# A change to a kernel

A Trainium2 kernel in Tile. Each change is traced through the code before it is run; then its result is given, and at the end why.

## The inputs

From the reference program:

~~~python
D_MODEL = 1024
BATCH = 1
SEQ = 512
DEPTH = 2
HEAD_DIM = 64
N_HEADS_A = 8
N_HEADS_B = 8
N_KV_HEADS_B = 2
DILATED_BRANCHES = ((128, 1), (512, 4), (2048, 16))
WINDOW_B = 128
REL_BUCKETS = 32
REL_MAX_DIST = 1024
N_REL_HEADS = N_HEADS_A + N_HEADS_B
D_ATTN_IN = (3 * N_HEADS_A + N_HEADS_B + 2 * N_KV_HEADS_B) * HEAD_DIM
D_ATTN_OUT = (N_HEADS_A + N_HEADS_B) * HEAD_DIM
RWKV_HEAD = 64
RWKV_HEADS = D_MODEL // RWKV_HEAD
DECAY_LORA = 64
AAA_LORA = 64
GATE_LORA = 128
D_FF = 4 * D_MODEL
N_ATTN_LAYERS = (DEPTH + 1) // 2
N_RWKV_LAYERS = DEPTH // 2
NORM_EPS = 1e-6
GN_EPS = 64e-5
NEG_INF = -1e30
F32 = jnp.float32
DEPTH_2 = 1
PLE_DIM = 256
S5_WIDTH = 512
S5_GROUP = 16
S5_GROUPS = S5_WIDTH // S5_GROUP
S5_STATE = 64
S5_DT_MIN = 1e-3
S5_DT_MAX = 1e-1
LRU_WIDTH = 1280
LRU_HEADS = 10
LRU_HEAD_DIM = LRU_WIDTH // LRU_HEADS
LRU_C = 8.0
CONV_WIDTH = 4
IN_COLS = 2 * S5_WIDTH + 2 * LRU_WIDTH + 2 * D_MODEL
_drawn_inputs = setup_inputs
def setup_inputs(seed=0):
    out = dict(first_inputs(seed))
    for name, value in second_inputs(seed + 1).items():
        if name != "x":
            out[name + "_2"] = value
    return out
def setup_inputs(seed=0):
    import zlib
    import numpy as np
    out = dict(_drawn_inputs(seed))
    spreads = {}
    factors = {'attn_sink': 8.0,
     'rk_gn_b': 4.613,
     'rk_w1': 5.709,
     'rk_w2': 6.013,
     's5_a_re_2': 64.0,
     's5_a_im_2': 37.576,
     's5_log_dt_2': 45.056,
     's5_b_re_2': 52.864,
     's5_b_im_2': 54.632,
     's5_c_re_2': 52.768,
     's5_c_im_2': 51.952,
     'conv_b_2': 5.697,
     'lru_b_a_2': 44.761,
     'lru_b_x_2': 8.0,
     'g_post_2': 2.849}
    for name, (base, spread) in spreads.items():
        noise = np.random.default_rng([zlib.crc32(name.encode()), seed]).standard_normal(out[name].shape)
        drawn = base * np.exp(spread * noise) if base else spread * noise
        out[name] = __import__('jax').numpy.asarray(drawn.astype(out[name].dtype))
    for name, factor in factors.items():
        out[name] = (out[name] * factor).astype(out[name].dtype)
    return out
~~~

## The kernel

This version passes the check below. Parts that the changes do not touch are left out, as marked.

~~~python
import math
from contextlib import ExitStack
import numpy as np
import concourse.bass as bass
import concourse.tile as tile
from concourse import mybir
from concourse._compat import with_exitstack
from concourse.masks import make_identity
F32 = mybir.dt.float32
F32R = mybir.dt.float32r
AF = mybir.ActivationFunctionType
ALU = mybir.AluOpType
AX = mybir.AxisListType
PSUM = bass.MemoryType.PSUM
S = 512
D = 1024
NT = 4
KD = 8
class Net:
# ... lines 20 to 28 left out
    def weave(self, streams, slow=1.0):
# ... lines 30 to 109 left out
    def pool(self, ctx, name, bufs=1, **k):
        return ctx.enter_context(self.tc.tile_pool(name=name, bufs=bufs, reuse_waits="tile", **k))
    def weights(self, ctx, raw=3, hl=5):
        self.wraw = self.pool(ctx, "wraw", raw)
        self.whl = self.pool(ctx, "whl", hl)
# ... lines 115 to 121 left out
    def chunk(self, *srcs):
# ... lines 123 to 125 left out
        raw = self.wraw.tile([128, 1024], F32, name="raw", tag="raw")
        hi = self.whl.tile([128, 1024], F32R, name="whi", tag="whi")
        lo = self.whl.tile([128, 1024], F32R, name="wlo", tag="wlo")
# ... lines 129 to 150 left out
    def new_ut(self, name="ut"):
        hi = self.ut.tile([128, KD, S], F32R, name=name + "h", tag=name + "h")
        lo = self.ut.tile([128, KD, S], F32R, name=name + "l", tag=name + "l")
# ... lines 154 to 165 left out
    def norm_T(self, h, g_ap):
        gb = self.bcast(g_ap)
        hi, lo = self.new_ut()
        def tile(i):
            u = self.nrm.tile([128, D], F32, name="u", tag="u")
            r = self.rstd(h[i])
            self.nc.vector.scalar_tensor_tensor(out=u, in0=h[i], scalar=r, in1=gb, op0=ALU.mult, op1=ALU.mult)
            self.transpose_split(u, i, hi, lo)
# ... lines 174 to 179 left out
    def mm3(self, out, lhs, rhs, start, stop):
        mm = self.nc.tensor.matmul
        mm(out, lhsT=lhs[0], rhs=rhs[0], start=start, stop=False)
        mm(out, lhsT=lhs[0], rhs=rhs[1], start=False, stop=False)
        mm(out, lhsT=lhs[1], rhs=rhs[0], start=False, stop=stop)
    def bank(self):
        return self.ps.tile([128, 512], F32, name="mm", tag="mm")
# ... lines 187 to 193 left out
    def mlp(self, h, g_pre, w1, w2, g_post, side=None):
        nc, tc = self.nc, self.tc
        G = 4
# ... lines 197 to 203 left out
        with ExitStack() as c0:
# ... lines 205 to 219 left out
            def down(g, ch):
                ws = [self.chunk(w2[g * 1024 + j * 256:g * 1024 + (j + 1) * 256, ch * 512:(ch + 1) * 512]
# ... lines 222 to 262 left out
    def proj_tm_parts(self, w, c0, u, evac, nk=KD):
        ws = [self.chunk(w[j * 256:(j + 1) * 256, c0:c0 + 512].rearrange("(k p) c -> p k c", p=128))
# ... lines 265 to 273 left out
    def attention(self, h, g_pre, w_in, sink, w_out, rel_table, onehot, biasc, scratch, g_post):
# ... lines 275 to 277 left out
        with ExitStack() as c:
            at, sp, small, po = self.pool(c, "at"), self.pool(c, "sp", 2), self.pool(c, "small", 4), self.pool(c, "po", space=PSUM)
# ... lines 280 to 296 left out
            V, A, G = nc.vector, nc.scalar, nc.gpsimd
            PE, AC, DV, PO = "PE", "Activation", "DVE", "Pool"
            cols = lambda w, c0: w[:, c0:c0 + 128].rearrange("(k p) c -> p k c", p=128)
            rows = lambda w, j, c0: w[j * 256:(j + 1) * 256, c0:c0 + 512].rearrange("(k p) c -> p k c", p=128)
# ... lines 301 to 307 left out
            done, heard = [0] * 8, [0] * 16
# ... lines 309 to 316 left out
            def prepare():
# ... lines 318 to 320 left out
                        raws[n] = self.wraw.tile([128, 1024], F32, name="raw", tag="raw")
# ... lines 322 to 324 left out
                for n in range(4, len(order)):
                    yield lambda: held["w"] >= n - 4
                    load(n + 2)
                    hi = self.whl.tile([128, 1024], F32R, name="whi", tag="whi")
                    lo = self.whl.tile([128, 1024], F32R, name="wlo", tag="wlo")
# ... lines 330 to 334 left out
            def biases():
                for c, e in ((c, e) for c in range(8) for e in range(2)):
                    yield lambda: 2 * c + e < 3 or heard[2 * c + e - 3] == NT
                    lo, n = (384, 896) if c < 4 else (128, 384)
# ... lines 339 to 352 left out
            def heads_k(p):
                t = at.tile([128, 2, 2, S], F32R, name="ks", tag="ks", bufs=3)
                half = [slice(0, 64), slice(64, 128)]
                for y in range(2):
                    for e in range(2):
                        yield AC, p
                        A.activation(out=t[half[y], e, 0], in_=p[half[e]], func=AF.Copy)
# ... lines 360 to 364 left out
            def project():
                def bank():
                    held["mm"] += 1
                    return self.bank()
                def product(n):
                    yield lambda: n in wt and held["mm"] < 2
                    p = bank()
                    for k in range(KD):
                        if k % 2 == 0:
                            yield PE, *wt[n], p
                        self.mm3(p, (wt[n][0][:, k, :], wt[n][1][:, k, :]), (u[0][:, k, :], u[1][:, k, :]), k == 0, k == KD - 1)
                    held["w"] += 1
                    return p
                def values(i):
                    yield lambda: held["mm"] < 2 and 5 in wt
                    p = bank()
                    t = slice(i * 128, (i + 1) * 128)
                    for k in range(KD):
                        wh, wl = wt[2 + k // 2]
                        if k % 2 == 0:
                            yield PE, wh, p
                        self.mm3(p, (u[0][:, k, t], u[1][:, k, t]), (wh[:, k % 2, :], wl[:, k % 2, :]), k == 0, k == KD - 1)
                    if i % 2 == 0:
                        va.append(sp.tile([128, 2, 512], F32, name="va", tag="va", bufs=2))
                    vs[i] = va[-1][:, i % 2]
                    yield AC, p
                    A.activation(out=vs[i], in_=p, func=AF.Copy)
                    held["mm"] -= 1
# ... lines 393 to 399 left out
                yield from heads_q(0, ps[0])
                ks[0] = yield from heads_k(ps[1])
                held["mm"] -= 2
                for i in range(NT):
                    yield from values(i)
                held["w"] += 4
                n = 6
                for c in range(1, 8):
                    if c == 4:
                        p = yield from product(n)
                        yield lambda: done[1] == 4
                        kv = yield from heads_k(p)
                        held["mm"] -= 1
                        p = yield from product(n + 1)
                        vt = self.nrm.tile([128, D], F32, name="gbt", tag="gbt")[:, 0:S]
                        yield AC, p
                        A.activation(out=vt, in_=p, func=AF.Copy)
# ... lines 417 to 423 left out
                        vb = at.tile([128, NT, 128], F32, name="vb")
                        yield AC, pt
                        A.activation(out=vb, in_=pt, func=AF.Copy)
                        held["pt"] -= 1
                        n += 2
                    p = yield from product(n)
                    n += 1
                    if c < 4:
                        pk = yield from product(n)
                    yield lambda: c < 3 or done[c - 3] == 4
                    yield from heads_q(c, p)
                    held["mm"] -= 1
                    if c < 4:
                        p = pk
                        ks[c] = yield from heads_k(p)
# ... lines 439 to 442 left out
                yield lambda: n + 3 in wt and held["close"] == 7 and held["mm"] == 0
                po_ = [bank() for _ in range(2)]
                for k in range(8):
                    if k == 7:
                        yield lambda: held["close"] == 8
                    for i in range(2):
# ... lines 449 to 451 left out
                        self.mm3(po_[i], (oT[k][:, 0, t], oT[k][:, 1, t]), (wh[:, k % 2, :], wl[:, k % 2, :]), k == 0, k == 7)
                wt["out"] = [wt[n + j] for j in range(4)], po_
            def unit(s):
                for m in range(s, 32, UNITS):
# ... lines 456 to 461 left out
                    if c not in acc:
                        acc[c] = [small.tile([128, NT, 2], F32, name=nm, tag=nm, bufs=2) for nm in ("mn", "den")] + [
                            po.tile([128, S], F32, name="pv", tag="pv", bufs=2)]
# ... lines 465 to 475 left out
                    for e in range(2):
                        yield DV, ps[e], tts[c, e]
                        if e == 0:
                            pr2 = (self.nrm.tile([128, D], F32, name="u", tag="u") if s else
                                   sp.tile([128, D], F32, name="pr", tag="pr", bufs=1))
# ... lines 481 to 487 left out
                    for e in range(2):
                        yield AC, prs[e]
                        A.activation(out=prs[e][:, :n], in_=prs[e][:, :n], func=AF.Exp, scale=-1.0, bias=mn[:, i, e:e + 1],
                                     accum_out=den[:, i, e:e + 1])
                    for e in range(2):
# ... lines 493 to 503 left out
                        else:
                            yield AC, pt
                            A.activation(out=x[:, :j1 - j0], in_=pt[:, :j1 - j0], func=AF.Copy)
# ... lines 507 to 513 left out
                    done[c] += 1
            def close():
                for c in range(8):
                    yield lambda: done[c] == 4
                    mn, den, pv = acc[c]
                    if c > 3:
                        es = small.tile([128, NT, 2], F32, name="es", tag="es", bufs=2)
                        yield DV, mn
                        V.tensor_tensor(out=es, in0=mn, in1=sk[:, 2 * c - 8:2 * c - 6].unsqueeze(1).to_broadcast([128, NT, 2]),
                                        op=ALU.add)
                        yield AC, es
                        A.activation(out=es, in_=es, func=AF.Exp)
                        yield DV, es, den
                        V.tensor_tensor(out=den, in0=den, in1=es, op=ALU.add)
                    yield DV, den
                    V.reciprocal(out=den, in_=den)
                    oo = self.nrm.tile([128, D], F32, name="gbt", tag="gbt")
                    rb, ot = oo[:, 0:S].rearrange("p (i e d) -> p i e d", i=NT, e=2), oo[:, S:D]
                    yield DV, den
                    V.tensor_copy(out=rb, in_=den.unsqueeze(3).to_broadcast([128, NT, 2, 64]))
                    yield lambda: held["pt"] < 2
                    held["pt"] += 1
                    yield PE, rb
                    pt = self.pt.tile([128, S], F32, name="ptr", tag="ptr")
                    for i in range(NT):
                        nc.tensor.matmul(pt[:, i * 128:(i + 1) * 128], lhsT=rb[:, i].rearrange("p e d -> p (e d)"), rhs=self.ident,
                                         start=True, stop=True)
                    yield AC, pt
                    A.activation(out=ot, in_=pt, func=AF.Copy)
                    held["pt"] -= 1
                    yield DV, ot, pv
                    of = oo[:, 0:S]
                    V.tensor_tensor(out=of.rearrange("p (i t) -> p i t", t=128), in0=backwards(pv), in1=backwards(ot), op=ALU.mult)
                    t = oT[c] = at.tile([128, 2, S], F32R, name=f"oT{c}", tag="qs", bufs=3) if c == 7 else \
                        sp.tile([128, 2, S], F32R, name=f"oT{c}", tag="va" if c > 4 else f"oT{c}", bufs=2 if c > 4 else 1)
                    yield AC, of
                    yield from split(t[:, 0], t[:, 1], of)
                    held["close"] += 1
            self.weave([(close(), 0.0)] + [(unit(s), 0.1) for s in range(UNITS)] + [(biases(), 0.0), (prepare(), 0.3), (project(), 0.0)])
            outs = [at.tile([128, 2, D], F32, name="ao", tag="ks", bufs=3) for _ in range(2)]
            outs = [x[:, i] for x in outs for i in range(2)]
            for ch in range(2):
                ws, ps = wt["out"] if ch == 0 else ([self.chunk(rows(w_out, j, 512)) for j in range(4)], [])
                for i in range(NT):
# ... lines 558 to 560 left out
                    else:
                        p = self.bank()
                        for k in range(8):
                            wh, wl = ws[k // 2]
                            self.mm3(p, (oT[k][:, 0, t], oT[k][:, 1, t]), (wh[:, k % 2, :], wl[:, k % 2, :]), k == 0, k == 7)
# ... lines 566 to 590 left out
    def sincos_small(self, pool, th, n, tag):
# ... lines 592 to 598 left out
        c1 = 6.28125
        c2 = float(np.float32(2 * np.pi - c1).view(np.uint32) & np.uint32(0xfffff000)) if False else 0.0019350051879882812
        c3 = 2 * np.pi - c1 - c2
        v.scalar_tensor_tensor(out=r, in0=k, scalar=-c1, in1=th, op0=ALU.mult, op1=ALU.add)
# ... lines 603 to 625 left out
    def cmul_parts(self, eng, pool, ore, oim, ar, ai, br, bi, shape, tag, neg_im=False, tags=None):
# ... lines 627 to 631 left out
        eng.tensor_tensor(out=t2, in0=ar, in1=bi, op=ALU.mult)
        yield
        eng.tensor_tensor(out=ore, in0=ar, in1=br, op=ALU.mult)
# ... lines 635 to 643 left out
    def s5_prep(self, keep, a_re, a_im, log_dt, b_re, b_im, c_re, c_im, s5_d, conv_w, conv_b, b_a, b_x, lam, ks_d, es_d, cs_d):
        nc, tc = self.nc, self.tc
        V, G = nc.vector, nc.gpsimd
        TT = lambda e, o, a, b, op: e.tensor_tensor(out=o, in0=a, in1=b, op=op)
        STT = lambda e, o, a, s, b, o0, o1: e.scalar_tensor_tensor(out=o, in0=a, scalar=s, in1=b, op0=o0, op1=o1)
        TS = lambda e, o, a, s1, s2, o0, o1: e.tensor_scalar(out=o, in0=a, scalar1=s1, scalar2=s2, op0=o0, op1=o1)
        M, AD, SU = ALU.mult, ALU.add, ALU.subtract
        k = {}
        with tc.tile_pool(name="s5e", bufs=1) as s5e:
# ... lines 653 to 655 left out
            for nm, ap, n in (("d", s5_d, 4), ("cw", conv_w, 40), ("cb", conv_b, 10), ("ba", b_a, 10), ("bx", b_x, 10),
# ... lines 657 to 711 left out
            for j in range(2, 9):
                self.cmul(V, s5e, pwr[:, :, j], pwi[:, :, j], pwr[:, :, j - 1], pwi[:, :, j - 1], pwr[:, :, 1],
                          pwi[:, :, 1], [16], "cm")
# ... lines 715 to 727 left out
            TT(V, zi, t1, t2, SU)
# ... lines 729 to 734 left out
            for j in range(8):
                a, b = s5e.tile([128, 16], F32, name=f"pha{j}"), s5e.tile([128, 16], F32, name=f"phb{j}")
                self.cmul(V, s5e, a, b, pr[-1][0], pr[-1][1], pr[-1][0], pr[-1][1], [16], "cm")
# ... lines 738 to 761 left out
            self.cmul(V, s5e, bbr, bbi, bb[0], bb[1], zr.unsqueeze(2).to_broadcast([128, 16, 16]),
                      zi.unsqueeze(2).to_broadcast([128, 16, 16]), [16, 16], "cm", tags=("tA", "tB"))
# ... lines 764 to 775 left out
            for j in range(4):
                for hp in range(2):
# ... lines 778 to 783 left out
                    self.cmul(V, s5e, wn[0], wn[1], b(pwr[:, pr_, 0:8], 3, 8), b(pwi[:, pr_, 0:8], 3, 8), b(bbr[:, pr_], 2, 8),
                              b(bbi[:, pr_], 2, 8), [2, 8, 16], "cw", tags=("tA", "tB"))
# ... lines 786 to 803 left out
    def block2(self, h_src, kp, p, g_pre, w_in, w_glu, w_bs, w_a, w_x, w_bl, w_out, g_post, w_ple, w_gate,
               us_d, ks_d, ys_d, es_d, cs_d, h, before, out):
        nc, tc = self.nc, self.tc
        V, G, A = nc.vector, nc.gpsimd, nc.scalar
        TT = lambda e, o, a, b, op: e.tensor_tensor(out=o, in0=a, in1=b, op=op)
# ... lines 809 to 811 left out
        M, AD, SU = ALU.mult, ALU.add, ALU.subtract
        PE, AC, DV, PO = "PE", "Activation", "DVE", "Pool"
# ... lines 814 to 818 left out
        def w_of(n):
            c = dict(s=0, h=512, x=1024, g=2304)[order[n][0]] + order[n][1] * 128
# ... lines 821 to 827 left out
        before.close()
        with ExitStack() as c0:
            yp = self.pool(c0, "yp")
# ... lines 831 to 835 left out
            with ExitStack() as c2:
# ... lines 837 to 840 left out
                got, cnt = {}, dict(w=0)
                did = set()
                def prepare():
                    raws = {}
                    def load(n):
                        if n < len(order):
                            raws[n] = self.wraw.tile([128, 1024], F32, name="raw", tag="raw")
# ... lines 848 to 850 left out
                    for n in range(4, len(order)):
                        yield lambda: cnt["w"] >= n - 4
                        load(n + 2)
                        hi = self.whl.tile([128, 1024], F32R, name="whi", tag="whi")
                        lo = self.whl.tile([128, 1024], F32R, name="wlo", tag="wlo")
                        yield AC, raws[n]
                        ACT(hi, raws[n], AF.Copy)
                        yield DV, hi
                        TT(V, lo, raws[n], hi.bitcast(F32), SU)
                        wt[n] = [t.rearrange("p (a b) -> p a b", b=128) for t in (hi, lo)]
                def project():
# ... lines 862 to 866 left out
                    for n, (kind, k) in enumerate(order):
# ... lines 868 to 870 left out
                        else:
# ... lines 872 to 875 left out
                            for kk in range(KD):
                                self.mm3(pm, (wh[:, kk, :], wl[:, kk, :]), (u[0][:, kk, :], u[1][:, kk, :]), kk == 0, kk == KD - 1)
# ... lines 878 to 886 left out
                        elif kind == "x":
                            t = lp.tile([128, 3 + S], F32, name="xt", tag="xt", bufs=RING)
# ... lines 889 to 896 left out
                def s5_core():
# ... lines 898 to 916 left out
                    for j in range(4):
# ... lines 918 to 947 left out
                        lo = lambda t: t[:, :, 0:63]
                        for n in range(2):
                            TT(V, lo(m1), lo(zs[1 - n]), lo(e_i), M)
                            yield DV, zs[n]
                            TT(V, sp[n][:, :, 1:64], lo(zs[n]), lo(e_r), M)
                            yield DV, m1
                            TT(V, sp[n][:, :, 1:64], sp[n][:, :, 1:64], lo(m1), SU if n else AD)
# ... lines 955 to 995 left out
                        STT(V, ys[j][1], yj, 0.5, ys[j][0].bitcast(F32), M, SU)
                ths = {}
                def lru(s):
                    T = lambda nm, w=S: lp.tile([128, w], F32, name=nm, tag=f"{nm}{s}")
                    for k in range(s, 10, 2):
# ... lines 1001 to 1006 left out
                        cv = T("cv")
                        TS(V, cv, xt[:, 3:], col("cw", 30 + k), col("cb", k), M, AD)
                        for j in range(3):
                            yield DV, cv
                            STT(V, cv, xt[:, j:j + S], col("cw", j * 10 + k), cv, M, AD)
                        did.add(("x", k))
                        yield PE, cv
                        pa = self.bank()
                        nc.tensor.matmul(pa, lhsT=wg[:, 0, :], rhs=cv, start=True, stop=True)
                        yield PE, cv
                        px = self.bank()
                        nc.tensor.matmul(px, lhsT=wg[:, 1, :], rhs=cv, start=True, stop=True)
# ... lines 1019 to 1030 left out
                        yield DV, ti, cv
                        STT(V, ti, ti, 1.0, cv, AD, M)
                        yield AC, w_
                        ACT(cv, w_, AF.Square)
                        yield DV, cv, th_
                        STT(V, th_, cv, 1.0, th_, AD, M)
# ... lines 1037 to 1053 left out
                        TT(V, yl[k][1], ti, yl[k][0].bitcast(F32), SU)
                self.weave([(s5_core(), 0.0), (lru(0), 0.0), (lru(1), 0.0), (prepare(), 0.2), (project(), 0.0)], 1.1)
            with ExitStack() as c2:
# ... lines 1057 to 1059 left out
                def mmk(pm, w, src, ks, first, last):
                    for n, k in enumerate(ks):
                        self.mm3(pm, (w[0][:, n, :], w[1][:, n, :]), src[k],
                                 first and n == 0, last and n == len(ks) - 1)
                kc = lambda w, c, n: w[0:n * 128, c * 128:(c + 1) * 128].rearrange("(k p) c -> p k c", p=128)
                for k in range(4):
# ... lines 1066 to 1075 left out
                    STT(V, yg[k][1], tb, 0.25, yg[k][0].bitcast(F32), M, SU)
# ... lines 1077 to 1095 left out
                for k in range(8):
                    ACT(mh[:, k, :], mg[k], AF.Copy, scale=0.5)
                    STT(V, ml[:, k, :], mg[k], 0.5, mh[:, k, :].bitcast(F32), M, SU)
            with ExitStack() as c3:
# ... lines 1100 to 1103 left out
                for ch in range(2):
                    ws = [self.chunk(w_out[j * 256:(j + 1) * 256, ch * 512:(ch + 1) * 512].rearrange("(k p) c -> p k c", p=128))
                          for j in range(4)]
                    for i in range(NT):
                        pm = self.bank()
                        t = slice(i * 128, (i + 1) * 128)
                        for k in range(8):
                            wh, wl = ws[k // 2]
                            self.mm3(pm, (mh[:, k, t], ml[:, k, t]), (wh[:, k % 2, :], wl[:, k % 2, :]), k == 0, k == 7)
# ... lines 1113 to 1125 left out
                for k in range(2):
# ... lines 1127 to 1131 left out
                    TT(V, pT[:, 1, k, :], t2_, pT[:, 0, k, :].bitcast(F32), SU)
                for ch in range(2):
                    cc = slice(ch * 512, (ch + 1) * 512)
                    wp = self.chunk(w_ple[:, cc].rearrange("(k p) c -> p k c", p=128))
                    ws = [self.chunk(w_gate[j * 256:(j + 1) * 256, cc].rearrange("(k p) c -> p k c", p=128)) for j in range(4)]
                    for i in range(NT):
                        t = slice(i * 128, (i + 1) * 128)
                        pm = self.bank()
                        for k in range(8):
                            wh, wl = ws[k // 2]
                            self.mm3(pm, (xh[:, k, t], xl[:, k, t]), (wh[:, k % 2, :], wl[:, k % 2, :]), k == 0, k == 7)
                        pq = self.bank()
                        for k in range(2):
                            self.mm3(pq, (pT[:, 0, k, t], pT[:, 1, k, t]), (wp[0][:, k, :], wp[1][:, k, :]), k == 0, k == 1)
# ... lines 1146 to 1150 left out
    def split(self, hi, lo, src):
        nc = self.nc
        nc.scalar.activation(out=hi, in_=src, func=AF.Copy)
        nc.vector.tensor_tensor(out=lo, in0=src, in1=hi.bitcast(F32), op=ALU.subtract)
    def rwkv(self, g_pre, mu_p, mu_n, w_r, w_k, w_v, w_o, k_k, k_a, r_k, gn_w, gn_b, w0, w1, w2, a0, a1, a2,
             g1, g2, g_post, rkv_d, y_d, nd_d, xd_d, masks, h, h_d, before, after):
        nc, tc = self.nc, self.tc
        V, G = nc.vector, nc.gpsimd
        TT = lambda e, o, a, b, op: e.tensor_tensor(out=o, in0=a, in1=b, op=op)
# ... lines 1160 to 1163 left out
        M, AD, SU, BY = ALU.mult, ALU.add, ALU.subtract, ALU.bypass
        KAP = math.exp(-0.5)
        u = self.ut.tile([128, KD, S + 2], F32, name="u_pad", tag="uth")
# ... lines 1167 to 1169 left out
        def tile(i):
            nc.sync.dma_start(out=h_d[i * 128:(i + 1) * 128, :], in_=h[i])
            ui = self.nrm.tile([128, D], F32, name="u", tag="u")
            rs = self.rstd(h[i])
            STT(V, ui, h[i], rs, g_in, M, M)
            for half in range(2):
                p = self.pt.tile([128, 4, 128], F32, name="ptr", tag="ptr")
                for q in range(4):
                    k = half * 4 + q
                    nc.tensor.transpose(p[:, q, :], ui[:, k * 128:(k + 1) * 128], self.ident)
                uo = u[:, half * 4:half * 4 + 4, 1 + i * 128:1 + (i + 1) * 128]
                if half:
                    V.tensor_copy(out=uo, in_=p)
                else:
                    ACT(uo, p, AF.Copy)
        yield tile
        with ExitStack() as c0:
            prm = self.pool(c0, "rprm", side="right")
            with ExitStack() as c1:
                vp = self.pool(c1, "vrow")
                vcs = []
                cols = {}
                for n, lst in enumerate(((("mp", mu_p, 48), ("mn", mu_n, 48)),
                                         (("kk", k_k, 8), ("ka", k_a, 8), ("rk", r_k, 8), ("gw", gn_w, 8), ("gb", gn_b, 8),
                                          ("w0", w0, 16), ("a0", a0, 16)))):
                    rows = sum(x[2] for x in lst)
                    vt = vp.tile([rows, 128], F32, name=f"vrow{n}")
# ... lines 1197 to 1201 left out
                    pt = self.pt.tile([128, rows], F32, name="ptr", tag="ptr")
                    nc.tensor.transpose(pt, vt, self.ident[0:rows, 0:rows])
                    vc = prm.tile([128, rows], F32, name=f"vcol{n}")
# ... lines 1205 to 1208 left out
            TT(V, c0v, col("mp", 0, 48), col("mn", 0, 48), AD)
# ... lines 1210 to 1222 left out
            for hp in range(2):
                hs = slice(64 * hp, 64 * hp + 64)
                TS(V, cmat[hs, hs], self.ident[hs, hs], -1.0 / 64, None, AD, BY)
# ... lines 1226 to 1236 stand in the diff
                        STT(V, t, u[:, k, 2:S + 2], col("mn", c * 8 + k), t, M, AD)
                        self.split(m[:, 0, :], m[:, 1, :], t)
                        res.append(m)
                    return res
                def proj(wt, mx, evac):
                    p = self.bank()
                    for k in range(KD):
                        self.mm3(p, (wt[0][:, k, :], wt[1][:, k, :]), (mx[k][:, 0, :], mx[k][:, 1, :]), k == 0, k == KD - 1)
                    evac(p)
                kc = lambda w, c: w[:, c:c + 128].rearrange("(k p) c -> p k c", p=128)
                def lora1(w, mx, func, dst, scale=1.0, post=False):
                    wt = self.chunk2(w) if w.shape[-1] == 64 else None
                    def ev(p):
                        ACT(dst, p, func, scale=scale)
                        if post:
                            TS(V, dst, dst, 0.5, 0.5, M, AD)
                    proj(wt or self.chunk(kc(w, 0)), mx, ev)
                def big(w, n, mx):
                    for j in range(KD):
                        def ev(p):
                            t = tmp.tile([128, S], F32, name="pt_", tag="pt_")
                            ACT(t, p, AF.Copy)
                            nc.sync.dma_start(out=rkv_d[n, j * 128:(j + 1) * 128, :], in_=t)
                        proj(self.chunk(kc(w, j * 128)), mx, ev)
                big(w_k, 1, mix(2))
                for j, (w, c, f) in enumerate(((w1, 1, AF.Tanh), (a1, 4, AF.Copy))):
                    t = tmp.tile([128, S], F32, name="lt", tag="lt", bufs=2)
                    th = tmp.tile([128, S], F32R, name="lth", tag="lth", bufs=2)
                    lora1(w, mix(c), f, t)
                    ACT(th, t, AF.Copy)
                    for d in range(2):
# ... lines 1268 to 1283 stand in the diff
                cm = sh.tile([128, 520], mybir.dt.bfloat16, name="cm")
                V.memset(cm, 1.0)
                V.memset(cm.rearrange("p (c t) -> p c t", t=65)[:, :, 0:1], 0.0)
                zb = sh.tile([128, 128], mybir.dt.bfloat16, name="zb")
# ... lines 1288 to 1295 left out
                T2 = lambda tag, bufs=2: tp.tile([128, 520], F32, name="tmp", tag=tag, bufs=bufs)
# ... lines 1297 to 1299 left out
                c64 = lambda t: t[:, :S].rearrange("p (c t) -> p c t", t=64)
                c65 = lambda t: t.rearrange("p (c t) -> p c t", t=65)
                flat = lambda t: t.rearrange("p a b -> p (a b)")
                chunk_of = lambda n: (n, 7 - n)
# ... lines 1304 to 1310 stand in the diff
                    TS(V, selr[:, 2 * p:2 * p + 2], sel2, col("rk", p), None, M, BY)
                def head_bcast(r, t):
                    yield AC, r
                    ACT(t.rearrange("p (a b) -> p a b", b=64), r.unsqueeze(2).to_broadcast([128, 8, 64]), AF.Copy)
                    yield PE, t
                    b = bank()
# ... lines 1317 to 1322 stand in the diff
                    for e in range(2):
                        nc.sync.dma_start(out=w[H(e), :, 0, :], in_=w2[:, :, rows(p)].rearrange("d l c -> l d c"))
                        nc.sync.dma_start(out=w[H(e), :, 1, :], in_=a2[:, :, rows(p)].rearrange("d l c -> l d c"))
                    yield AC, w
# ... lines 1327 to 1329 left out
                    TT(V, wl, w, wh.bitcast(F32), SU)
                    st["w"] = wh, wl
                    yield lambda: done["tail"] >= 2 * (p + 1 - 1)
                    k, r = (ld.tile([128, S], F32, name=n, tag=n, bufs=1) for n in "kr")
                    nc.sync.dma_start(out=k, in_=rkv_d[1, rows(p), :])
                    nc.sync.dma_start(out=r, in_=rkv_d[0, rows(p), :])
# ... lines 1336 to 1350 left out
                    b = yield from head_bcast(rn, t)
# ... lines 1352 to 1354 left out
                def half(p, st, d):
# ... lines 1356 to 1359 left out
                    def lora(j):
# ... lines 1361 to 1363 left out
                        done["lora"] += 1
# ... lines 1365 to 1368 left out
                    b = lora(0)
# ... lines 1370 to 1374 left out
                    b = lora(1)
# ... lines 1376 to 1380 left out
                    V.tensor_tensor_scan(out=P, data0=cm, data1=l, initial=0.0, op0=M, op1=AD)
# ... lines 1382 to 1389 left out
                    ACT(ex, P, AF.Exp, scale=KAP if d else -KAP)
                    yield lambda: "kk" in st
                    k, r, kk = st["k"], st["r"], st["kk"]
                    yield DV, kd, k
# ... lines 1394 to 1401 stand in the diff
                    for h in range(2):
                        yield lambda: done["bk"] >= 2 * p + h - 1
                        bk = st["bk", d, h] = arp.tile([128, 4, 2, 64], F32, name=f"bk{d}{h}", tag=f"bk{d}{h}", bufs=1)
                        c = slice(4 * (h ^ d), 4 * (h ^ d) + 4)
# ... lines 1406 to 1409 left out
                        TT(V, bk[:, :, 1 - d, :], c64(kd)[:, c], e3, M)
                        yield DV, kk, ex
                        TT(V, A[:, c, d, :], c64(kk)[:, c], be, M)
                        yield DV, ta, ez
                        TT(V, bk[:, :, d, :], c64(ta)[:, c], e3, M)
                        yield DV, ex, r
                        TT(V, A[:, c, 1 - d, :], c64(r)[:, c], af, M)
                        done["side", d] += 1
# ... lines 1418 to 1422 left out
                    done["tail"] += 1
# ... lines 1424 to 1426 left out
                        MM(b[Q(i % 4), i // 4 * 2:i // 4 * 2 + 2], kd[:, i * 32:i * 32 + 32], selr[:, 2 * p:2 * p + 2], True, True)
                    yield DV, b
                    V.tensor_copy(out=st["bns"][:, d], in_=b[:, 0:8])
                    st["bonus", d] = True
# ... lines 1431 to 1440 stand in the diff
                            for j in range(2):
                                for d in range(2):
                                    c = chunk_of(2 * i + j)[d]
                                    MM(b[:, j, 128 * d:128 * d + 128], bks(d, c)[H(hp)], flat(ar[d][H(hp), c]), True, True)
                            yield DV, b
                            TT(V, at[:, :, hp, 0::2, :], b.rearrange("p j (d x) -> p j d x", d=2), mk.unsqueeze(1).to_broadcast([128, 2, 2, 128]), M)
                        yield DV, at
                        for g in (2, 3, 0, 1):
                            d = g // 2
                            e = 64 * d + 32 * (g % 2)
                            s_ = at[Q(g), :, :, 2 * d, e:e + 32].rearrange("p j h t -> p (j h) t")
# ... lines 1452 to 1455 left out
                        done["pre"] += i == 3
                        st["at", i] = at
                        yield PE, *bk
# ... lines 1459 to 1462 left out
                        done["bk"] += i % 2
                        yield AC, b
                        for j in range(2):
                            ACT(at[:, j, :, 1].rearrange("p h (d x) -> p h d x", d=2), b[:, j].rearrange("p d (h x) -> p h d x", h=2), AF.Copy)
                        st["q", i] = at
                def inverse(p, st):
                    yield lambda: done["pre"] > p
# ... lines 1470 to 1483 left out
                        yield DV, X
                    for e in range(2):
                        V.memset(flat(X[H(e)])[:, e:512:34], 1.0)
# ... lines 1487 to 1493 stand in the diff
                    uv = [uvp.tile([128, 8, 2, 64], F32, name=f"uv{d}", tag=f"uv{d}") for d in range(2)]
                    st["uv"] = uv
                    for d in range(2):
# ... lines 1497 to 1506 left out
                    done["early"] += 1
                def merge(p, st):
                    yield lambda: done["inverse"] > p and done["early"] > p
# ... lines 1510 to 1524 left out
                    mx, rsb = yb, zb
                    b = bank().rearrange("p (x t) -> p x t", t=32)
                    for i in range(4):
                        if i % 2 == 0:
                            yield PE, st["at", i], mx
                        for x in range(4 * i, 4 * i + 4):
                            for d in range(2):
                                o = 32 + 32 * d
                                MM(b[Q((1, 2)[d] if x % 2 else 3 * d), x, :], st["at", i][Q(3 * d), x // 2 % 2, x % 2, 2 * d, o:o + 32], mx[Q(3 * d), x, :], True, True)
# ... lines 1534 to 1538 left out
                    for x in range(16):
                        if x % 8 == 0:
                            yield PE, rsb, mx
                        for d in range(2):
                            MM(b[Q(1 + d if x % 2 else 3 * d), x, :], rsb[Q(1 + d), x, :], mx[Q(1 + d), x, :], True, True)
                    for d in range(2):
                        for hp in range(2):
                            yield AC, b
                            ACT(t3[Q(3 * d), hp::2, 32 - 32 * d:64 - 32 * d], b[Q(1 + d if hp else 3 * d), hp::2], AF.Copy)
                    st["merged"] = True
                    done["merge"] += 1
# ... lines 1550 to 1556 stand in the diff
                        at = st["q", i]
                        for j in range(2):
                            cs = chunk_of(2 * i + j)
                            for d in range(2):
                                MM(b[H(d), j, :, 0, :], ar[d][:, cs[d], d, :], self.ident.rearrange("p (h x) -> p h x", h=2), True, True)
                            for hp in range(2):
                                for d in range(2):
                                    MM(b[H(d), j, hp, 1, :], at[:, j, hp, 2 * d, H(d)], uv[d][:, cs[d], hp, :], True, True)
                        return b
                    for i in range(4):
                        yield lambda: ("q", min(i + 1, 3)) in st and done["step"] >= 2 * (4 * p + i - 3) + 2
                        at = st["q", i]
                        if i == 0:
                            yield PE, at, *uv
                            b = ahead(0)
                        yield AC, b
                        ax = mp.tile([128, 4, 128], F32, name="ax", tag="ax")
# ... lines 1574 to 1593 left out
                        for j in range(2):
                            for d in range(2):
                                for hp in range(2):
                                    MM(b[H(hp), j, d, :], ta[:, d, j, hp, :], lhs(at[:, j], d, hp), True, True)
                        yield DV, b
                        m = mp.tile([128, 2, 2, 128], F32, name="m", tag="m", bufs=3)
                        for d in range(2):
                            cs = slice(6 - 2 * i, 8 - 2 * i) if d else slice(2 * i, 2 * i + 2)
                            r = ar[d][:, cs, 1 - d, :]
                            TT(V, m[:, :, d, H(d)], b[:, :, d, H(d)], r[:, ::-1] if d else r, AD)
                        i4 = lambda t: t.rearrange("p j d x -> p j (d x)")[:, :, 64:192].rearrange("p j (d x) -> p j d x", d=2)
                        TT(V, i4(m), i4(b), ident2.unsqueeze(1).unsqueeze(1).to_broadcast([128, 2, 2, 64]), AD)
                        st["m", i] = m
# ... lines 1607 to 1614 stand in the diff
                        if n:
                            MM(cp, zb, zb.unsqueeze(1).to_broadcast([128, 2, 128]), True, False)
                        for d in range(2):
                            for hp in range(2):
# ... lines 1619 to 1621 left out
                    for n in range(8):
# ... lines 1623 to 1638 left out
                                    ACT(o_, i, AF.Copy, scale=w)
                        yield AC, cp
                        for d in range(2):
                            ACT(o[H(d), chunk_of(n)[d]].rearrange("p h v -> p (h v)"), cp[H(d), d, :], AF.Copy)
# ... lines 1643 to 1649 stand in the diff
                    for d in range(2):
                        nc.sync.dma_start(out=w[:, d, :], in_=g2[d][:, rows(p)])
                    ys = []
                    for d in range(2):
                        y = TQ()
                        b = yield from head_bcast(st["bns"][:, d], y)
# ... lines 1656 to 1658 left out
                    yield lambda: done["step"] >= 8 * p + 8
# ... lines 1660 to 1683 left out
                    done["post"] += 1
# ... lines 1685 to 1690 left out
                    yield DV, ys[0], ys[1]
                    TT(V, ys[0], ys[0], ys[1], AD)
                    nc.sync.dma_start(out=y_d[rows(p), :], in_=ys[0])
# ... lines 1694 to 1700 stand in the diff
                fin, yr = self.pool(c1, "rfin"), self.pool(c1, "yr", 3)
                yh, yl = self.new_ut()
                for k in range(8):
                    t = yr.tile([128, S], F32, name="yraw", tag="yraw")
# ... lines 1705 to 1710 left out
                for ch in range(2):
                    ws = [self.chunk(w_o[j * 256:(j + 1) * 256, ch * 512:(ch + 1) * 512].rearrange("(k p) c -> p k c", p=128))
                          for j in range(4)]
                    for i in range(NT):
                        pm = self.bank()
                        t = slice(i * 128, (i + 1) * 128)
                        for k in range(8):
                            wh, wl = ws[k // 2]
                            self.mm3(pm, (yh[:, k, t], yl[:, k, t]), (wh[:, k % 2, :], wl[:, k % 2, :]), k == 0, k == 7)
# ... lines 1720 to 1724 left out
    def chunk2(self, w):
        nc = self.nc
        raw = self.wraw.tile([128, 1024], F32, name="raw", tag="raw")
        hi = self.whl.tile([128, 1024], F32R, name="whi", tag="whi")
        lo = self.whl.tile([128, 1024], F32R, name="wlo", tag="wlo")
        for d in range(2):
            nc.sync.dma_start(out=raw.rearrange("p (k d c) -> p k d c", d=2, c=64)[:, :, d, :],
                              in_=w[d].rearrange("(k p) c -> p k c", p=128))
        self.split(hi, lo, raw)
        return hi.rearrange("p (a b) -> p a b", b=128), lo.rearrange("p (a b) -> p a b", b=128)
# ... lines 1735 to 1762 left out
def kernel_body(ctx: ExitStack, tc: tile.TileContext, a: dict, out: bass.AP):
# ... lines 1764 to 1770 left out
    def open_pools(c, inner, *mm):
        n.psum(c, *mm)
        n.weights(c)
# ... lines 1774 to 1777 left out
    def mlp(layer, h, side=None):
        return n.mlp(h, g[layer, 2:3], a['mlp_w1'][layer], a['mlp_w2'][layer], g[layer, 3:4], side)
# ... lines 1780 to 1788 left out
    before, inner, kept = ExitStack(), ExitStack(), {}
# ... lines 1790 to 1801 left out
    part = then(part, lambda _: n.rwkv(g[1, 0:1], *[
        a['rk_' + k][0] if k not in ('k_k', 'k_a', 'gn_w', 'gn_b') else a['rk_' + k] for k in (
            'mu_prev', 'mu_next', 'w_r', 'w_k', 'w_v', 'w_o', 'k_k', 'k_a')], a['rk_r_k'].rearrange("l h n -> l (h n)"),
# ... lines 1805 to 1811 left out
    def second(h):
        kept["h"] = h
        return mlp(1, h, lambda: kept.update(n.s5_prep(
# ... lines 1815 to 1823 left out
def kernel(**inputs):
    import concourse.bacc as _bacc
    from concourse.bass_utils import run_bass_kernel_spmd as _run
# ... lines 1827 to 1839 left out
~~~

## The check

Each version is built for the chip and then run in the instruction-level simulator with its race detector on. The run must end, and the outputs must be finite and agree with the reference within bounds. A version can fail by a data race, a semaphore race, a deadlock, NaN or inf, wrong values, a read of memory that it has not written, or a refusal by the build. The simulator fills memory that was never written with NaN and refuses most reads of bytes that still belong to an earlier tile. Tile gives a tile its slot at its first write; tiles of one tag take their slots in the order in which the code first writes them, while other ready work may be reordered; a deadlock over slots is found when the kernel is built.

## Change 1, to the kernel above

~~~diff
--- before.py
+++ after.py
@@ -1226,11 +1226,13 @@
             lhl = prm.tile([128, 2, 2, S], F32R, name="lhl")
             lg = [prm.tile([128, S], F32, name=f"lg{d}") for d in range(2)]
             with ExitStack() as c1:
-                mxp, tmp = self.pool(c1, "mxp", 12), self.pool(c1, "mtmp", 3)
-                def mix(c):
+                tmp = self.pool(c1, "mtmp", 3)
+                cm = ExitStack()
+                mxp = self.pool(cm, "mxp", 12)
+                def mix(c, pool=mxp):
                     res = []
                     for k in range(KD):
-                        m = mxp.tile([128, 2, S], F32R, name="mx", tag="mx")
+                        m = pool.tile([128, 2, S], F32R, name="mx", tag="mx")
                         t = tmp.tile([128, S], F32, name="mt", tag="mt")
                         ACT(t, u[:, k, 1:S + 1], AF.Copy, scale=c0v[:, c * 8 + k:c * 8 + k + 1])
                         STT(V, t, u[:, k, 0:S], col("mp", c * 8 + k), t, M, AD)
@@ -1268,16 +1270,22 @@
                         hs = slice(64 * d, 64 * d + 64)
                         V.tensor_copy(out=lhl[0:64, d, j], in_=th[hs])
                         TT(V, lhl[64:128, d, j], t[hs], th[hs].bitcast(F32), SU)
-                big(w_v, 2, mix(3))
                 big(w_r, 0, mix(0))
                 xg = mix(5)
                 for d in range(2):
                     lora1(g1[d], xg, AF.Tanh, lg[d], 0.5, True)
+                cm.close()
+                cv = ExitStack()
+                xv = mix(3, self.pool(cv, "mxv", KD, side="right"))
             before.close()
             with ExitStack() as c1:
                 P1 = lambda nm, bufs, **k: self.pool(c1, nm, bufs, **k)
                 sh, stp, ld, tp = P1("sh", 1), P1("stp", 2), P1("ld", 1), P1("tp", 2)
-                arp, uvp, qp, mp = P1("arp", 3), P1("uvp", 2), P1("qp", 9), P1("mp", 2)
+                arp, uvp, qp = P1("arp", 2), P1("uvp", 2), P1("qp", 4)
+                cw = ExitStack()
+                self.weights(cw, 2, 2)
+                vout = self.pool(cw, "vout")
+                late = {}
                 pm, pu = P1("pm", 5, space=PSUM), P1("pu", 3, space=PSUM)
                 mk = sh.tile([128, 2, 128], F32, name="mk")
                 nc.sync.dma_start(out=mk, in_=masks.rearrange("d p t -> p d t"))
@@ -1304,7 +1312,7 @@
                 rows = lambda p: slice(p * 128, (p + 1) * 128)
                 PE, AC, DV, PO = "PE", "Activation", "DVE", "Pool"
                 sts = [{} for _ in range(8)]
-                done = dict(merge=0, lora=0, tail=0, early=0, bk=0, pre=0, inverse=0, mid=0, post=0, step=0)
+                done = dict(values=0, merge=0, lora=0, tail=0, early=0, bk=0, pre=0, inverse=0, mid=0, post=0, step=0)
                 done["side", 0] = done["side", 1] = 0
                 selr = sh.tile([128, 16], F32, name="selr")
                 for p in range(8):
@@ -1317,6 +1325,34 @@
                     for i in range(NT):
                         nc.tensor.transpose(b[:, i * 128:(i + 1) * 128], t[:, i * 128:(i + 1) * 128], self.ident)
                     return b
+                def values():
+                    ws = {}
+                    def weight(j):
+                        raw = self.wraw.tile([128, 1024], F32, name="raw", tag="raw")
+                        nc.sync.dma_start(out=raw.rearrange("p (a b) -> p a b", b=128), in_=w_v[:, rows(j)].rearrange("(k p) c -> p k c", p=128))
+                        hi, lo = (self.whl.tile([128, 1024], F32R, name=n, tag=n) for n in ("whi", "wlo"))
+                        yield AC, raw
+                        ACT(hi, raw, AF.Copy)
+                        yield DV, hi
+                        TT(V, lo, raw, hi.bitcast(F32), SU)
+                        ws[j] = [t.rearrange("p (a b) -> p a b", b=128) for t in (hi, lo)]
+                    yield from weight(0)
+                    for j in range(KD):
+                        if j + 1 < KD:
+                            yield from weight(j + 1)
+                        b = bank()
+                        for k in range(KD):
+                            if k % 2 == 0:
+                                yield PE, *ws[j]
+                            self.mm3(b, (ws[j][0][:, k, :], ws[j][1][:, k, :]), (xv[k][:, 0, :], xv[k][:, 1, :]), k == 0, k == KD - 1)
+                        yield AC, b
+                        t = vout.tile([128, S], F32, name="vo", tag="vo")
+                        ACT(t, b, AF.Copy)
+                        nc.sync.dma_start(out=rkv_d[2, rows(j), :], in_=t)
+                        done["values"] = j + 1
+                    cv.close()
+                    cw.close()
+                    late.update(mp=P1("mp", 2), arp=P1("arl", 1), o=P1("ol", 1), qp=self.pool(c0, "qpl", 5, side="right"))
                 def front(p, st):
                     yield lambda: done["lora"] >= 4 * p
                     w = ld.tile([128, 2, 2, 128], F32, name="w", tag="w")
@@ -1394,8 +1430,8 @@
                     TT(V, kd, kd, k, M)
                     yield DV, ta, kk
                     TT(V, ta, ta, kk, M)
-                    yield lambda: done["step"] >= 8 * (p - 3 + 1) and done["post"] >= p - 3
-                    A = st["ar", d] = arp.tile([128, 8, 2, 64], F32, name=f"ar{d}", tag=f"ar{d}")
+                    yield lambda: done["step"] >= 8 * (p - 3 + 1) and done["post"] >= p - 3 and (p < 2 or late)
+                    A = st["ar", d] = (late["arp"] if p % 3 == 2 else arp).tile([128, 8, 2, 64], F32, name=f"ar{d}", tag=f"ar{d}")
                     if "wc" not in st:
                         st["wc"] = stp.tile([128, 2, 8], F32, name="wc", tag="wc", bufs=3)
                         st["bns"] = stp.tile([128, 2, 8], F32, name="bns", tag="bns", bufs=4)
@@ -1431,10 +1467,10 @@
                 def scores(p, st):
                     nt_ = T2("nt", 1)[:, :S].rearrange("p (a b) -> p a b", b=32)
                     for i in range(4):
-                        yield lambda: min(done["side", 0], done["side", 1]) > 2 * p + i // 2 and done["step"] >= 2 * (4 * p + i - 9) + 2
+                        yield lambda: min(done["side", 0], done["side", 1]) > 2 * p + i // 2 and done["step"] >= 2 * (4 * p + i - 9) + 2 and (4 * p + i < 4 or late)
                         bk, ar = ([st[x] for x in y] for y in ((("bk", 0, i // 2), ("bk", 1, i // 2)), (("ar", 0), ("ar", 1))))
                         bks = lambda d, c: flat(bk[d][:, c % 4])
-                        at = qp.tile([128, 2, 2, 3, 128], F32, name="at", tag="at")
+                        at = (late["qp"] if (4 * p + i) % 9 > 3 else qp).tile([128, 2, 2, 3, 128], F32, name="at", tag="at")
                         for hp in range(2):
                             yield PE, *bk, *ar
                             b = bank().rearrange("p (j x) -> p j x", j=2)
@@ -1487,7 +1523,7 @@
                         nc.sync.dma_start(out=xd_d[p].rearrange("x (i e t) -> x i e t", e=2, t=32)[:, :, e, :], in_=X[H(e)])
                     done["inverse"] += 1
                 def early(p, st):
-                    yield lambda: done["pre"] > p
+                    yield lambda: done["pre"] > p and done["values"] > p
                     v = ld.tile([128, S], F32, name="v", tag="v")
                     nc.sync.dma_start(out=v, in_=rkv_d[2, rows(p), :])
                     yield lambda: done["step"] >= 8 * (p - 1)
@@ -1550,7 +1586,8 @@
                 def lhs(at, d, hp):
                     return flat(at[:, hp])[:, 64 + 128 * d:192 + 128 * d]
                 def mid(p, st):
-                    yield lambda: "merged" in st
+                    yield lambda: "merged" in st and late
+                    mp = late["mp"]
                     ar, uv, tt = [st["ar", d] for d in range(2)], st["uv"], tts[p % 2]
                     def ahead(i):
                         b = bank().rearrange("p (j h e x) -> p j h e x", j=2, h=2, e=2)
@@ -1607,8 +1644,8 @@
                         b = nx
                     done["mid"] += 1
                 def chain(p, st):
-                    yield lambda: done["post"] > p - 1
-                    o = uvp.tile([128, 8, 2, 64], F32, name="o", tag="o", bufs=1)
+                    yield lambda: done["post"] > p - 1 and late
+                    o = late["o"].tile([128, 8, 2, 64], F32, name="o", tag="o")
                     st["o"] = o
                     def free(n):
                         cp = pu.tile([128, 2, 128], F32, name="cp", tag="cp")
@@ -1643,7 +1680,7 @@
                         cp = nx
                         done["step"] += 1
                 def post(p, st):
-                    yield lambda: done["step"] >= 8 * p and ("bonus", 0) in st and ("bonus", 1) in st
+                    yield lambda: done["step"] >= 8 * p and ("bonus", 0) in st and ("bonus", 1) in st and done["values"] > p
                     w = ld.tile([128, 2, 128], F32, name="wg", tag="wg")
                     v = ld.tile([128, S], F32, name="v", tag="vg")
                     nc.sync.dma_start(out=v, in_=rkv_d[2, rows(p), :])
@@ -1694,7 +1731,7 @@
                 def each(f):
                     for p in range(8):
                         yield from f(p, sts[p])
-                self.weave([(each(f), 0.0) for f in (
+                self.weave([(values(), 0.0)] + [(each(f), 0.0) for f in (
                     chain, mid, inverse, early, merge, scores, front, lambda p, st: half(p, st, 0), lambda p, st: half(p, st, 1), post)])
             h = after()
             with ExitStack() as c1:
~~~

### Trace

1. Hunks in order.
- a: `mxp` moves into its own stack `cm`; `mix` takes a `pool` argument.
- b: `big(w_v, 2, mix(3))` goes. After `cm.close()`, `xv = mix(3, ...)` fills a right-side pool `mxv` of 8.
- c: `arp` 3 to 2, `qp` 9 to 4, `mp` removed; pools `wraw`, `whl` (2 each) and `vout` on stack `cw`; dict `late`.
- d: `done` gains `values`.
- e: new stream `values`, which writes `rkv_d[2]`, closes `cv` and `cw`, then opens `mp`, `arl`, `ol`, `qpl`.
- f: `half` takes `ar` from `late["arp"]` when p % 3 == 2, gated on `late`.
- g: `scores` takes `at` from `late["qp"]` when (4p+i) % 9 > 3.
- h: `early` and `post` gain `done["values"] > p`.
- i: `mid` and `chain` gate on `late`; `o` moves to `ol`.
- j: `values()` heads the weave list.

2. Hunk a. Does `cm` collide with the later tile `cm = sh.tile([128, 520], ...)`? `cm.close()` runs in the first block, and the name is rebound only afterwards; the scan then reads the tile. The default `pool=mxp` is bound at definition. Within this block the order is `tmp`, then `mxp`, so closing `mxp` first is LIFO. No collision.

3. Hunk b. `xv` is 8 tiles of 2*512*4 = 4096 B in 8 slots of tag `mx`, so none is displaced. All are written by `self.split` before `before.close()`, reading `u`, `c0v` and `tmp`, which are still open. `mxv` sits on the right, on top of `prm`, so the left-side closes of `c1` and `before` are not blocked by it. Its 32 KiB comes after 48 KiB of `mxp` has been given back.

4. Hunk e, weights. `weight(0)`, then at j=0 `weight(1)`: two `whi` and two `wlo` slots. At j=1 `weight(2)` takes the slots of `ws[0]`, whose last matmuls were written in trip 0. At j=6 `weight(7)` takes those of `ws[5]`; at j=7 none is loaded. ScalarE writes `hi` before VectorE reads it, and VectorE writes `lo` before PE. Operand layout: `w_v[:, rows(j)]` viewed as p, k, c has the columns of the former `kc(w, j * 128)`; `rows` is already the lambda here, not the integer of the vector loop. The product is `lhsT` [128,128] by `xv[k]` [128,512], 512 fp32, one bank. `start` falls on k=0 only, `stop` on the last term of k=7, and interleaved matmuls go to other tiles' banks. The Trainium skill's PSUM page limits the first-matmul clear to the bank and quadrants written, so they cannot disturb this sum.

5. Does `b = bank()` before `yield PE` upset the ring of five? The slot comes at the first write, so another stream may take a slot in between without harm. Can the banks deadlock? During `values`, `mid` is held at its first yield with no bank; it formerly had both `b` and `nx`. `values` holds one. The population does not grow, and each printed holder goes on to its evacuation without waiting for `late`.

6. DRAM order. `rkv_d[2, rows(j)]` is written, then `done["values"] = j + 1`. `early(p)` and `post(p)` read it only when values > p: p=0 after trip 0, p=7 after trip 7. So each read is traced after its write and gets its dependency. The printed lines of `front` load indices 1 and 0 only. No printed reader is left ungated.

7. Could the gates form a circle? `values` yields no condition, only engine hints, so it reaches `late.update` in any case. Before then: `half` p=0,1 need step >= -16 and -8, met; p=2 stops for `late`. `scores` does m=0..3 and stops at m=4. `chain` and `mid` stop at p=0. `post(0)` may go as far as `done["step"] >= 8`. `early(0)` fills one of the two `uv` slots, and `early(1)` stops at `done["pre"] > 1`, since `scores` has finished only one pair. After `late`, all former gates apply alone. A truthy dict serves as the condition's value. No circle.

8. Slot rotation of `ar`. arp: p=0,1,3,4,6,7 in two slots; late: 2,5. p=3 takes p=0's slot, gated by step >= 8, the end of chain 0. p=5 takes p=2's, gated by step >= 24. p=7 takes p=4's, gated by step >= 40. Each reuse is three pairs apart, exactly as with three slots.

9. `at`: m=0..3 in `qp`, 4..8 in `late`, 9..12 in `qp` again, 13..17 in `late`, up to m=31 (31 % 9 = 4, late). m=9 replaces m=0, gated by step >= 2; m=13 replaces m=4, gated by step >= 10; m=31 replaces m=22. Distance nine in each case, so the old gate still fits.

10. Closing pools inside the weave. `cv.close()` drops `mxv`, the top right pool, after the last matmuls reading `xv` are traced. `cw.close()` drops `vout`, `whl`, `wraw`, the top left ones as printed (`pm`, `pu` are PSUM). The new pools reuse addresses still being read by queued matmuls and the `vo` DMA; the pools are made with `reuse_waits="tile"`, and Tile tracks those accessors. `P1` and `c0` name stacks still open. At the end `c1` closes mp/arl/ol on the left and `c0` closes `qpl` before `prm`.

11. Space. Late phase: ar 16+8 KiB, at 24+30, `o` 4, mp as before: the old sum. Early phase removes ar 8, at 30, o 4 and mp, and adds raw 8, hi/lo 16, vout 2, mxv 32 = 58. Net +16 KiB less mp. Printed parts of mp are ax 4 and m 6, and `ta` lies in left-out lines, so growth is at most about 6 KiB. `qpl` also stays open through the final projection, +30 KiB, where sh, tp, arp and the rest are gone but the weights return. Neither total can be formed.

12. Names: is `mp` used outside `mid`? The printed part of `chain` uses `pu` and `late["o"]`; lines 1623 to 1638 are left out. `self.weights(cw, 2, 2)` overwrites `self.wraw` and `self.whl`; the final `self.chunk` needs fresh ones. `open_pools` calls `n.weights(c)`, and `before.close()` ... `h = after()` already bracket this section; that `after` does it is not printed.

13. Weighing. No printed line yields a fault. The riskiest new access is the late pools' writes over `mxv` and `whl` bytes, closed by tracing every reader before `cv.close()` and by `reuse_waits="tile"`. What remains is space in the early phase or the final projection, and hidden uses of `mp`. The forecast is a pass, with a build refusal as the likeliest alternative.

Verdict before the run: it passes the check (chance of passing: 77 in 100).

### Result

The version passed the check. It also gave the right result on a Trainium2 chip.

## Why change 1 passed

A near version was refused by the build:

~~~text
ValueError: Not enough space for pool "mxv" with 32 kb per partition, max_allocated=0 in MemoryType.SB. There was 7.5625 kb per partition left
  Pool allocated at kernel.py:111
  line 1871, in kernel: kernel_body(tc, args, out)
~~~

From that version to this one:

~~~diff
--- before.py
+++ after.py
@@ -1227,5 +1227,7 @@
             lg = [prm.tile([128, S], F32, name=f"lg{d}") for d in range(2)]
             with ExitStack() as c1:
-                mxp, tmp = self.pool(c1, "mxp", 12), self.pool(c1, "mtmp", 3)
+                tmp = self.pool(c1, "mtmp", 3)
+                cm = ExitStack()
+                mxp = self.pool(cm, "mxp", 12)
                 def mix(c, pool=mxp):
                     res = []
@@ -1273,5 +1275,6 @@
                 for d in range(2):
                     lora1(g1[d], xg, AF.Tanh, lg[d], 0.5, True)
-                cv = c0.enter_context(ExitStack())
+                cm.close()
+                cv = ExitStack()
                 xv = mix(3, self.pool(cv, "mxv", KD, side="right"))
             before.close()
@@ -1282,5 +1285,5 @@
                 cw = ExitStack()
                 self.weights(cw, 2, 2)
-                vout = self.pool(cw, "vout", 2)
+                vout = self.pool(cw, "vout")
                 late = {}
                 pm, pu = P1("pm", 5, space=PSUM), P1("pu", 3, space=PSUM)
~~~

The place where the near version ran out of room is the right-side pool `mxv`, which opens while pools of the first phase are still live. It holds eight tiles of 2 x 512 x 4 = 4096 bytes, or 32 KiB per partition.

In the near version `mxp` and `tmp` shared one stack that stayed open, and the build had 7.5625 KiB left when `mxv` asked for 32. The passing version opens `tmp` first, puts `mxp` on `cm`, and calls `cm.close()` before `xv = mix(3, self.pool(cv, "mxv", KD, side="right"))`. That returns 12 x 4 = 48 KiB, so by the message's figure about 55.56 KiB is free and about 23.56 remains after `mxv`. The cut of `vout` from two slots to one comes in a pool opened after the refused line, so it did not remove this refusal; whether the second block needed those 2 KiB is not shown. `tmp` survives because `mix` still uses it. The rule comes from the message together with the code: an open pool keeps its space even when its tiles are no longer needed.

Later, `cv.close()` and `cw.close()` come after every matmul and copy that uses `xv`, `whl` and `vout` has been traced, and only then are the late pools opened. The gates on `late` and `done["values"] > p` keep users from running before the pools exist or before `rkv_d[2]` is written. The slot gates still match distances of three for `ar` and nine for `at`. The race detector and the chip run agree with this.

The trace in hindsight. The forecast was right. Step 3 decided it: `mxv` needs 32 KiB after 48 KiB of `mxp` has been given back, and step 2 had checked the closing order. Steps 7, 8 and 9 close the gates and the slot distances. The result settles the doubts left open in steps 11 and 12: the early and late totals fit, the final projection fits with `qpl` open, the weight pools are fresh for `self.chunk`, and no left-out line needs the old `mp`. Those doubts rested on left-out lines, as did the absence of other readers of `rkv_d[2]` in step 6.

To carry over. When a change carries tiles from one phase into the next in a new pool, add up the pools still open at the line that opens it, and check that the large one no longer needed is the top open pool on its side when it is closed, and that it is closed before that line.
